# A change to a kernel

A Trainium2 kernel in raw Bass. Each change is traced through the code before it is run; then its result is given, and at the end why.

## The inputs

From the reference program:

~~~python
D_MODEL = 1024
BATCH = 1
SEQ = 256
DEPTH = 2
N_MIXERS = 2
N_A = (DEPTH + 1) // 2
N_B = DEPTH // 2
EPS = 1e-6
MLA_HEADS = 16
MLA_Q_LORA = 384
MLA_KV_LORA = 256
MLA_NOPE = 64
MLA_ROPE = 32
MLA_V = 64
MLA_IN = MLA_Q_LORA + MLA_KV_LORA + MLA_ROPE
ROPE_THETA = 10000.0
Q_BLOCK = 128
HG_HEADS = 8
HG_DK = 128
HG_DV = D_MODEL // HG_HEADS
HG_WIDTH = HG_HEADS * HG_DK
HG_VWIDTH = HG_HEADS * HG_DV
HG_IN = 2 * HG_WIDTH + 2 * HG_VWIDTH
HG_CHUNK = 64
D_FF = 3584
N_EXPERTS = 8
TOP_K = 2
D_FF_EXPERT = 3584
kernel_name = 'hybrid_mla_hgrn2_moe'
_drawn_inputs = setup_inputs
def setup_inputs(seed: int = 0) -> dict:
    key = jax.random.key(seed)
    ks = jax.random.split(key, 26)
    x = jax.random.normal(ks[0], (BATCH, SEQ, D_MODEL), jnp.float32)
    offset = jax.random.randint(ks[1], (BATCH, 1), 0, 1024, dtype=jnp.int32)
    positions = jnp.arange(SEQ, dtype=jnp.int32)[None, :] + offset
    return {
        'x': x,
        'positions': positions,
        'mix_norm': _gain(ks[2], (DEPTH, D_MODEL)),
        'ffn_norm': _gain(ks[3], (DEPTH, D_MODEL)),
        'final_norm': _gain(ks[4], (D_MODEL,)),
        'mla_w_in': _w(ks[5], (N_A, D_MODEL, MLA_IN), D_MODEL),
        'mla_q_norm': _gain(ks[6], (N_A, MLA_Q_LORA)),
        'mla_w_q_up': _w(ks[7], (N_A, MLA_Q_LORA, MLA_HEADS * (MLA_NOPE + MLA_ROPE)), MLA_Q_LORA),
        'mla_kv_norm': _gain(ks[8], (N_A, MLA_KV_LORA)),
        'mla_w_kv_up': _w(ks[9], (N_A, MLA_KV_LORA, MLA_HEADS * (MLA_NOPE + MLA_V)), MLA_KV_LORA),
        'mla_w_o': _w(ks[10], (N_A, MLA_HEADS * MLA_V, D_MODEL), MLA_HEADS * MLA_V),
        'hgrn_w_in': _w(ks[11], (N_B, D_MODEL, HG_IN), D_MODEL),
        'hgrn_lower_bounds': 0.5 * jax.random.normal(ks[12], (DEPTH, HG_WIDTH), jnp.float32),
        'hgrn_out_norm': _gain(ks[13], (N_B, HG_DV)),
        'hgrn_w_o': _w(ks[14], (N_B, HG_VWIDTH, D_MODEL), HG_VWIDTH),
        'ffn_w_gate': _w(ks[15], (N_A, D_MODEL, D_FF), D_MODEL),
        'ffn_w_up': _w(ks[16], (N_A, D_MODEL, D_FF), D_MODEL),
        'ffn_w_down': _w(ks[17], (N_A, D_FF, D_MODEL), D_FF),
        'moe_router': _w(ks[18], (N_B, D_MODEL, N_EXPERTS), D_MODEL),
        'moe_w_gate': _w(ks[19], (N_B, N_EXPERTS, D_MODEL, D_FF_EXPERT), D_MODEL),
        'moe_w_up': _w(ks[20], (N_B, N_EXPERTS, D_MODEL, D_FF_EXPERT), D_MODEL),
        'moe_w_down': _w(ks[21], (N_B, N_EXPERTS, D_FF_EXPERT, D_MODEL), D_FF_EXPERT),
    }
def setup_inputs(seed=0):
    import zlib
    import numpy as np
    out = dict(_drawn_inputs(seed))
    spreads = {}
    factors = {}
    for name, (base, spread) in spreads.items():
        noise = np.random.default_rng([zlib.crc32(name.encode()), seed]).standard_normal(out[name].shape)
        drawn = base * np.exp(spread * noise) if base else spread * noise
        out[name] = __import__('jax').numpy.asarray(drawn.astype(out[name].dtype))
    for name, factor in factors.items():
        out[name] = (out[name] * factor).astype(out[name].dtype)
    return out
~~~

## The kernel

This version passes the check below. Parts that the changes do not touch are left out, as marked.

~~~python
from contextlib import ExitStack
import numpy as np
import concourse.bass as bass
from concourse import mybir
F32 = mybir.dt.float32
F32R = mybir.dt.float32r
I32 = mybir.dt.int32
U32 = mybir.dt.uint32
ALU = mybir.AluOpType
ACT = mybir.ActivationFunctionType
AX = mybir.AxisListType
P = 128
D = 1024
SEQ = 256
TT = SEQ // P
KD = D // P
HALF = 512
EPS = 1e-6
HEADS, NOPE, ROPE, VD = 16, 64, 32, 64
QL, KVL = 384, 256
MLA_IN = QL + KVL + ROPE
QD = NOPE + ROPE
ROPE_THETA = 10000.0
HG, DK, CH = 8, 128, 64
NCH = SEQ // CH
FF = 3584
FB = FF // HALF
E = 8
RAW, SPLIT, CW = 6, 3, 2048
# ... lines 30 to 35 stand in the diff
C_O = C_KVUP + N_KVUP
C_FFN = C_O + N_O
C_DOWN = C_FFN + 4 * FB
# ... lines 39 to 42 left out
MAX_EXTRA = 3
MAX_ITEMS = E + MAX_EXTRA
def dense_chunks(w):
# ... lines 46 to 52 stand in the diff
    for b in range(FB):
        for m in ("ffn_w_gate", "ffn_w_up"):
            out += [rows(w[m][0], 4 * q, 4 * q + 4, b * HALF, (b + 1) * HALF) for q in range(2)]
    out += [rows(w["ffn_w_down"][0], 2 * k, 2 * k + 2) for k in range(2 * FB)]
    for b in (2, 3, 0, 1, 4, 5, 6, 7):
        out += [rows(w["hgrn_w_in"][0], 4 * q, 4 * q + 4, b * HALF, (b + 1) * HALF) for q in range(2)]
# ... lines 59 to 72 left out
def trunk(nc, w, out):
# ... lines 74 to 76 left out
    def sem(name):
        return ctx.enter_context(nc.semaphore(name))
    with ctx:
# ... lines 80 to 87 left out
        ident = sb("ident", [P, P])
        ss = sb("ss", [P, 2 * TT])
        rms = sb("rms", [P, 2 * TT])
        warm = sb("warm", [P, 2])
# ... lines 92 to 94 left out
        rstd = sb("rstd", [P, 2 * TT])
        bank = [ctx.enter_context(nc.psum_tensor(f"bank{i}", [P, HALF], F32)) for i in range(8)]
        raw_loaded = [sem(f"raw_loaded{i}") for i in range(RAW)]
        hi_ready, lo_ready, chunk_used = sem("hi_ready"), sem("lo_ready"), sem("chunk_used")
# ... lines 99 to 109 left out
        const_ready = sem("const_ready")
# ... lines 111 to 115 left out
        def dve_link(ins):
            steps["dve"] += 1
            ins.then_inc(dve_step, 1)
            nc.vector.wait_ge(dve_step, steps["dve"])
# ... lines 120 to 140 left out
        def split_hi(c, base=0, turn=0):
            n = width(c)
            nc.scalar.wait_ge(raw_loaded[c % RAW], turn + 16 * (c // RAW + 1))
            if c >= SPLIT:
                nc.scalar.wait_ge(chunk_used, base + (c - SPLIT + 1))
            nc.scalar.activation(w_hi[:, c % SPLIT, 0:n], w_raw[:, c % RAW, 0:n],
                                 ACT.Copy).then_inc(hi_ready, 1)
        def split_lo(c, base=0):
            n = width(c)
            nc.vector.wait_ge(hi_ready, base + (c + 1))
            nc.vector.tensor_tensor(w_lo[:, c % SPLIT, 0:n], w_raw[:, c % RAW, 0:n],
                                    w_hi[:, c % SPLIT, 0:n].bitcast(F32),
                                    ALU.subtract).then_inc(lo_ready, 1)
        def chunk_here(c, base=0):
            nc.tensor.wait_ge(lo_ready, base + (c + 1))
        def weights(c, k, n0, n1, n):
            return w_hi[:, c % SPLIT, k * n + n0:k * n + n1], w_lo[:, c % SPLIT, k * n + n0:k * n + n1]
        def mm3(o, a, b, start, stop):
            nc.tensor.matmul(o, a[0], b[0], start=start, stop=False)
            nc.tensor.matmul(o, a[0], b[1], start=False, stop=False)
            return nc.tensor.matmul(o, a[1], b[0], start=False, stop=stop)
        def tok(a, k, t):
            return a[0][:, k, t * P:(t + 1) * P], a[1][:, k, t * P:(t + 1) * P]
        hnT = (hnT_hi, hnT_lo)
# ... lines 165 to 172 left out
        def rng(lo, hi):
            return range(lo, hi)
        def warm_sqrt():
            nc.scalar.activation(warm[:, 1:2], warm[:, 0:1], ACT.Sqrt)
        def norm_act(k, t):
            if k == 0:
                nc.scalar.wait_ge(x_loaded[t], 16)
            elif k < 4:
                nc.scalar.wait_ge(h_added, 4 * (k - 1) + 2 * (t + 1))
            nc.scalar.activation(hn[:, t, :], h[:, t, :], ACT.Square,
                                 accum_out=ss[:, t:t + 1]).then_inc(sq_done, 1)
            nc.scalar.wait_ge(ms_ready, TT * k + t + 1)
            nc.scalar.activation(rms[:, t:t + 1], ss[:, t:t + 1], ACT.Sqrt).then_inc(rms_ready, 1)
# ... lines 186 to 198 left out
        def transpose_pe(k, b0, t):
            nc.tensor.wait_ge(hn_ready, TT * k + t + 1)
            for g in range(2):
                for j in range(4):
                    col = (4 * g + j) * P
# ... lines 204 to 208 left out
        def transpose_act(k, b0, t):
            for g in range(2):
                nc.scalar.wait_ge(nT_done, 4 * k + 2 * t + g + 1)
                nc.scalar.activation(hnT_hi[:, 4 * g:4 * g + 4, t * P:(t + 1) * P],
                                     bank4(b0 + 2 * t + g), ACT.Copy).then_inc(nT_hi_ready, 1)
        def transpose_dve(k, b0, t):
            for g in range(2):
                nc.vector.wait_ge(nT_hi_ready, 4 * k + 2 * t + g + 1)
                nc.vector.tensor_tensor(hnT_lo[:, 4 * g:4 * g + 4, t * P:(t + 1) * P],
                                        bank4(b0 + 2 * t + g),
                                        hnT_hi[:, 4 * g:4 * g + 4, t * P:(t + 1) * P].bitcast(F32),
                                        ALU.subtract).then_inc(nT_lo_ready, 1)
        def transposed(k, t, g):
            nc.tensor.wait_ge(nT_lo_ready, 4 * k + 2 * t + g + 1)
        def out_proj_pe(c0, n_chunks, src, b0, before=None, between=None):
            def products(q, t):
                if before:
                    before(q, t)
                for k in range(2):
                    kt = 2 * q + k
# ... lines 229 to 233 left out
            for q in range(n_chunks - 2):
# ... lines 235 to 237 left out
                last.then_inc(chunk_used, 1)
                if between:
                    between(q)
            for t in range(TT):
                for q in (n_chunks - 2, n_chunks - 1):
# ... lines 243 to 245 left out
                    if t == TT - 1:
                        last.then_inc(chunk_used, 1)
                if t == 0:
                    last.then_inc(out_done, 1)
        def residual_dve(stage, t, c_last, b0):
            if t == 0:
                nc.vector.wait_ge(out_done, stage + 1)
            else:
                nc.vector.wait_ge(chunk_used, c_last + 1)
            for n in range(2):
                part = h[:, t, n * HALF:(n + 1) * HALF]
# ... lines 257 to 272 left out
        with ph:
            qg = sb("qg", [P, QL], where=ph)
# ... lines 275 to 285 left out
            cqv = sb("cqv", [P, TT, MLA_IN], where=ph)
            krp = sb("krp", [P, TT, QD], where=ph)
            krT = sb("krT", [P, SEQ], where=ph)
            cT_hi = sb("cT_hi", [P, 5, SEQ], F32R, where=ph)
            cT_lo = sb("cT_lo", [P, 5, SEQ], F32R, where=ph)
            q_sb = sb("q_sb", [P, TT, HEADS * QD], where=ph)
            qT = sb("qT", [QD, HEADS, SEQ], where=ph)
            kT = sb("kT", [QD, HEADS, SEQ], where=ph)
            rt = sb("rt", [P, 4, HEADS * ROPE // 2], where=ph)
            nmax = sb("nmax", [P, 4, TT], where=ph)
            psum_ = sb("prob_sum", [P, 4, TT], where=ph)
            prcp = sb("prcp", [P, 4, TT], where=ph)
# ... lines 298 to 304 stand in the diff
            trig_ready = sem("trig_ready")
            red_ready = sem("red_ready")
            cq_squared = sem("cq_squared")
            krp_ready = sem("krp_ready")
# ... lines 309 to 314 stand in the diff
            cT_lo_ready = sem("cT_lo_ready")
            krT_ready = sem("krT_ready")
            kr_spread = sem("kr_spread")
            q_copied = sem("q_copied")
            q_roped = sem("q_roped")
            kn_done = sem("kn_done")
            kn_copied = sem("kn_copied")
            v_done = sem("v_done")
            v_copied = sem("v_copied")
            qT_done = sem("qT_done")
            qT_copied = sem("qT_copied")
# ... lines 326 to 342 left out
            def _(pool):
                nc.gpsimd.memset(warm[:], 1.0).then_inc(const_ready, 1)
                pool_link(nc.gpsimd.memset(ident[:], 0.0))
                nc.gpsimd.affine_select(out=ident[:], in_=ident[:], compare_op=ALU.not_equal, fill=1.0,
                                        base=0, pattern=[[-1, P]], channel_multiplier=1
                                        ).then_inc(const_ready, 1)
# ... lines 349 to 352 left out
                nc.gpsimd.memset(krp[:], 0.0).then_inc(const_ready, 1)
                pool_link(nc.gpsimd.memset(mask[:], 0.0))
                for b in (0, 2):
                    nc.gpsimd.affine_select(out=mask[:, b * P:(b + 1) * P], in_=mask[:, b * P:(b + 1) * P],
                                            compare_op=ALU.is_ge, fill=NEG, base=0, pattern=[[-1, P]],
                                            channel_multiplier=1).then_inc(const_ready, 1)
                nc.gpsimd.wait_ge(const_ready, 5)
                nc.gpsimd.wait_ge(krT_ready, 1)
                nc.gpsimd.tensor_copy(kT[NOPE:QD, :, :],
                                      krT[NOPE:QD, :].unsqueeze(1).broadcast_to([ROPE, HEADS, SEQ])
                                      ).then_inc(kr_spread, 1)
# ... lines 364 to 386 stand in the diff
                act.wait_ge(const_ready, 3)
                nc.scalar.activation(cos[:], absr[:], ACT.Sin, bias=halfpi[:], scale=-1.0
                                     ).then_inc(trig_ready, 1)
# ... lines 390 to 426 stand in the diff
                    else:
# ... lines 428 to 436 stand in the diff
                                         ACT.Copy).then_inc(qT_copied, 1)
# ... lines 438 to 444 stand in the diff
                    act.wait_ge(probT_done, i + 1)
                    if i >= PT:
                        act.wait_ge(pv_done, i - PT + 1)
                    nc.scalar.activation(probT[:, i % PT, :], bank[2 + i % 2][:, 0:3 * P], ACT.Copy
                                         ).then_inc(probT_copied, 1)
                def o_act(u):
# ... lines 451 to 459 stand in the diff
                    if i % 2 == 0 and i >= 2:
                        o_act(i // 2 - 1)
                o_act(HEADS // 2 - 1)
                split_hi(C_O + 3)
                warm_sqrt()
                split_hi(C_FFN)
            @block.vector
            def _(dve):
# ... lines 468 to 476 left out
                dve.wait_ge(const_ready, 3)
# ... lines 478 to 488 left out
                dve_link(nc.vector.scalar_tensor_tensor(ang[:], absr[:], -p2, turns[:], ALU.mult, ALU.add))
                dve_link(nc.vector.scalar_tensor_tensor(turns[:], absr[:], -p3, ang[:], ALU.mult, ALU.add))
                nc.vector.tensor_scalar(turns[:], turns[:], float(np.float32(np.pi)), -float(np.float32(np.pi)),
# ... lines 492 to 510 stand in the diff
                def rotate(dst, src, t, n):
                    hf = ROPE // 2
                    c = cos[:, t, :].unsqueeze(1).broadcast_to([P, n, hf])
                    s = sin[:, t, :].unsqueeze(1).broadcast_to([P, n, hf])
                    x1, x2 = src[:, :, 0:hf], src[:, :, hf:ROPE]
# ... lines 516 to 518 left out
                    nc.vector.tensor_tensor(tmp[2], x2, c, ALU.mult)
                    dve_link(nc.vector.tensor_tensor(tmp[3], x1, s, ALU.mult))
# ... lines 521 to 541 stand in the diff
                    last = rotate(part, part, t, HEADS)
# ... lines 543 to 569 stand in the diff
                    dve.wait_ge(oT_hi_ready, u + 1)
                    nc.vector.tensor_tensor(hnT_lo[:, u, :], bank[4 + u % 2][:, 0:SEQ],
                                            hnT_hi[:, u, :].bitcast(F32), ALU.subtract
                                            ).then_inc(oT_lo_ready, 1)
                for i in range(3):
# ... lines 575 to 580 stand in the diff
                        scores_dve(i + 3)
                    if i % 2 and i >= 3:
                        o_dve(i // 2 - 1)
                o_dve(HEADS // 2 - 1)
                split_lo(C_O + 3)
                split_lo(C_FFN)
                residual_and_norm_dve(0, C_O + N_O - 1, 0, 4)
            @block.tensor
            def _(pe):
# ... lines 590 to 633 stand in the diff
                    for a in range(2):
                        for k in range(N_KVUP):
                            wk = weights(C_KVUP + k, 0, (2 * u + a) * P, (2 * u + a + 1) * P, 0)
                            last = mm3(bank[6 + u % 2][:, a * SEQ:(a + 1) * SEQ], wk,
                                       (cT_hi[:, 3 + k, :], cT_lo[:, 3 + k, :]), k == 0, k == N_KVUP - 1)
                    last.then_inc(kn_done, 1)
                pe.wait_ge(q_copied, 6)
                for t in range(TT):
                    for n in range(2):
                        for k in range(N_KVUP):
                            wv = [x[:, (C_KVUP + k) % SPLIT, n * 1024:(n + 1) * 1024].rearrange(
                                "p (a b) -> p a b", a=8)[:, :, NOPE:NOPE + VD] for x in (w_hi, w_lo)]
                            last = mm3(bank[2 * t + n][:, :].rearrange("p (a b) -> p a b", a=8),
                                       tok(cT, 3 + k, t), wv, k == 0, k == N_KVUP - 1)
# ... lines 648 to 668 stand in the diff
                    sbank = bank[SB[i % 3]]
                    nc.tensor.matmul(sbank[:, 0:P], qT[:, i, 0:P], kT[:, i, 0:P], start=True, stop=True)
                    nc.tensor.matmul(sbank[:, P:3 * P], qT[:, i, P:SEQ], kT[:, i, :],
                                     start=True, stop=True).then_inc(score_done, 1)
                def prob_transposes(i):
                    pe.wait_ge(prob_ready, i + 1)
                    if i >= 2:
# ... lines 676 to 682 stand in the diff
                    u, r = i // 2, (i % 2) * VD
                    if i % 2 == 0 and u >= 2:
                        pe.wait_ge(oT_lo_ready, u - 1)
                    ob = bank[4 + u % 2]
                    nc.tensor.matmul(ob[r:r + VD, 0:SEQ], v_sb[:, 0, i * VD:(i + 1) * VD],
# ... lines 688 to 695 stand in the diff
                        scores(i + 3)
                    if i:
                        values(i - 1)
                def o_here(q, t):
                    if (q, t) == (0, 1):
                        values(HEADS - 1)
                    pe.wait_ge(oT_lo_ready, 2 * q + 2)
                pe.wait_ge(masked, HEADS)
                out_proj_pe(C_O, N_O, hnT, 0, o_here)
        ph = ExitStack()
        with ph:
# ... lines 707 to 720 left out
            def _(act):
# ... lines 722 to 724 left out
                nc.scalar.activation(rt_hi[:], rt_raw[:], ACT.Copy).then_inc(rt_hi_ready, 1)
                for c in rng(C_FFN + 1, C_FFN + 3):
                    split_hi(c)
                def silu_act(b):
                    act.wait_ge(chunk_used, C_FFN + 4 * b + 2)
# ... lines 730 to 733 left out
                def hid_act(b):
                    for t in range(TT):
                        act.wait_ge(hidT_done, TT * b + t + 1)
                        nc.scalar.activation(hidT_hi[:, 4 * b:4 * b + 4, t * P:(t + 1) * P], bank4(4 + t),
                                             ACT.Copy).then_inc(hidT_hi_ready, 1)
# ... lines 739 to 751 left out
            def _(dve):
# ... lines 753 to 757 left out
                def hid_dve(b):
                    for t in range(TT):
                        dve.wait_ge(silu_ready, TT * b + t + 1)
                        dve.wait_ge(chunk_used, C_FFN + 4 * b + 4)
# ... lines 762 to 765 left out
                def hidT_dve(b):
                    for t in range(TT):
                        dve.wait_ge(hidT_hi_ready, TT * b + t + 1)
                        part = slice(4 * b, 4 * b + 4), slice(t * P, (t + 1) * P)
                        nc.vector.tensor_tensor(hidT_lo[:, part[0], part[1]], bank4(4 + t),
                                                hidT_hi[:, part[0], part[1]].bitcast(F32),
                                                ALU.subtract).then_inc(hidT_lo_ready, 1)
# ... lines 773 to 785 left out
            def _(pe):
                transpose_pe(1, 4, 0)
                def stream(c0, b0):
                    for q in range(2):
                        chunk_here(c0 + q)
                        for t in range(TT):
# ... lines 792 to 794 left out
                            for k in range(4):
                                kt = 4 * q + k
                                last = mm3(bank[b0 + t][:, :], tok(hnT, kt, t),
                                           weights(c0 + q, k, 0, HALF, HALF), kt == 0, kt == KD - 1)
                        last.then_inc(chunk_used, 1)
# ... lines 800 to 827 left out
        with ph:
# ... lines 829 to 894 left out
            def _(pool):
# ... lines 896 to 901 left out
                for t in range(TT):
                    part = amask[:, t * P:(t + 1) * P]
# ... lines 904 to 908 left out
            def _(act):
# ... lines 910 to 918 left out
                nc.scalar.activation(lbs[:], lbt[:], ACT.Exp).then_inc(lbe_ready, 1)
                def evacuate(B):
                    act.wait_ge(chunk_used, C_HG + 2 * B + 2)
# ... lines 922 to 937 left out
                for B in range(8):
# ... lines 939 to 942 left out
                    if B == 3:
                        act.wait_ge(b_ready, 1)
                        nc.scalar.activation(g1[:], g2[:], ACT.Exp).then_inc(eb_ready, 1)
                    if B == 4:
                        act.wait_ge(bl_ready, 1)
                        nc.scalar.activation(g3[:], g3[:], ACT.Exp).then_inc(ebl_ready, 1)
                        last_b = g2[:, :, :].rearrange("p a s -> p (a s)").rearrange(
                            "p (n c) -> p n c", c=CH)[:, :, CH - 1]
                        nc.scalar.activation(dec[:], last_b, ACT.Exp).then_inc(dec_ready, 1)
                    if B == 5:
                        act.wait_ge(qd_ready, 1)
                        nc.scalar.activation(g1[:], g2[:], ACT.Exp, scale=-1.0).then_inc(enb_ready, 1)
# ... lines 955 to 972 left out
                for i in range(HG + 2):
                    if i < HG:
                        act.wait_ge(o_done, i + 1)
                        for t in range(TT):
                            nc.scalar.activation(o_sb[:, t, i * DK:(i + 1) * DK], bank[4 + i % 2][:, t * DK:(t + 1) * DK], ACT.Square,
                                                 accum_out=oss[:, i, t:t + 1]).then_inc(o_squared, 1)
# ... lines 979 to 988 left out
            def _(dve):
# ... lines 990 to 992 left out
                nc.vector.tensor_tensor(lbt[:, 1, :], lbs[:, 1, :], lbm[:], ALU.subtract).then_inc(lbd_ready, 1)
# ... lines 994 to 1004 left out
                def gate_gain(n):
                    for t in range(TT):
                        part = sg[:, t, n * HALF:(n + 1) * HALF].rearrange("p (a n) -> p a n", n=DK)
# ... lines 1008 to 1097 left out
            def _(pe):
                for t in range(TT):
                    transpose_pe(2, 4, t)
                for B in range(8):
# ... lines 1102 to 1117 left out
                    for q in range(2):
# ... lines 1119 to 1121 left out
                        for k in range(4):
                            kt = 4 * q + k
# ... lines 1124 to 1133 left out
                        last.then_inc(chunk_used, 1)
# ... lines 1135 to 1184 left out
                out_proj_pe(C_HGO, 4, hnT, 0, lambda q, t: pe.wait_ge(ohT_lo_ready, 2 * q + 2),
                            lambda q: head_transposes(HG - 2 + q))
        ph = ExitStack()
        with ph:
# ... lines 1189 to 1204 left out
            before = sb("before", [P, P], where=ph)
# ... lines 1206 to 1244 left out
            G, U_, T_, Y, X = (0, 1), 2, 3, (4, 5), (6, 7)
# ... lines 1246 to 1293 left out
            def _(act):
# ... lines 1295 to 1299 left out
                nc.scalar.activation(wts[:, :, 0:1], wts[:, :, 0:1], ACT.Exp).then_inc(e2_ready, 1)
# ... lines 1301 to 1308 left out
                with act.Fori(0, n) as i:
                    base, turn = PER_ITEM * i, TURN * i
                    def silu_of(b):
                        act.wait_ge(chunk_used, base + (C_MOE + (2 if b == 0 else 6 * b)))
# ... lines 1313 to 1315 left out
                    def hT_of(b):
                        act.wait_ge(hT_done, FB * i + (b + 1) + PRIMED)
                        if b >= 2:
                            act.wait_ge(chunk_used, base + (C_MOE + 6 * (b - 1) + 4))
                        else:
                            act.wait_ge(chunk_used, base + C_MOE)
# ... lines 1322 to 1348 left out
            def _(dve):
# ... lines 1350 to 1413 left out
                with dve.Fori(0, n) as i:
# ... lines 1415 to 1426 left out
                    for k in range(AHEAD + 1, PER_ITEM + AHEAD + 1):
# ... lines 1428 to 1442 left out
                        elif k == PER_ITEM + 1:
                            for g in range(2):
                                dve.wait_ge(y_hi_ready, 2 * i + (g + 1))
                                part = slice(g * HALF, (g + 1) * HALF)
# ... lines 1447 to 1450 left out
                            for g in range(2):
                                for t in range(TT):
                                    dve.wait_ge(scattered, 4 * i + (2 * g + t + 1) + PRIMED)
                                    part = h[:, t, g * HALF:(g + 1) * HALF]
# ... lines 1455 to 1460 left out
            def _(pe):
# ... lines 1462 to 1478 left out
                def gather(item_no):
                    pe.wait_ge(onehot_ready, item_no + 1)
                    for g in range(2):
                        for j in range(4):
                            for t in range(TT):
                                col = (4 * g + j) * P
# ... lines 1485 to 1576 left out
~~~

## The check

Each version is built for the chip and then run in the instruction-level simulator with its race detector on. The run must end, and the outputs must be finite and agree with the reference within bounds. A version can fail by a data race, a semaphore race, a deadlock, NaN or inf, wrong values, a read of memory that it has not written, or a refusal by the build. The simulator fills memory that was never written with NaN and refuses most reads of bytes that still belong to an earlier tile.

## Change 1, to the kernel above

~~~diff
--- before.py
+++ after.py
@@ -30,6 +30,7 @@
 AHEAD = 2
 NEG = -1e30
 N_IN, N_QUP, N_KVUP, N_O = 3, 3, 2, 4
+IN_ROWS = ((0, 2), (2, 5), (5, 8))
 C_IN = 0
 C_QUP = C_IN + N_IN
 C_KVUP = C_QUP + N_QUP
@@ -46,7 +47,7 @@
     def rows(m, k0, k1, n0=0, n1=None):
         v = m[k0 * P:k1 * P, :].rearrange("(k p) n -> p k n", p=P)
         return v[:, :, n0:(n1 if n1 is not None else m.shape[1])]
-    out = [rows(w["mla_w_in"][0], 0, 3), rows(w["mla_w_in"][0], 3, 6), rows(w["mla_w_in"][0], 6, 8)]
+    out = [rows(w["mla_w_in"][0], k0, k1) for k0, k1 in IN_ROWS]
     out += [rows(w["mla_w_q_up"][0], k, k + 1) for k in range(3)]
     out += [rows(w["mla_w_kv_up"][0], k, k + 1) for k in range(2)]
     out += [rows(w["mla_w_o"][0], 2 * k, 2 * k + 2) for k in range(4)]
@@ -298,7 +299,12 @@
             v_sb = hn
             PB, PT = 4, 3
             SB = (0, 1, 6)
-            prob = q_sb[:, 0, 0:PB * 3 * P].rearrange("p (a n) -> p a n", a=PB)
+            SPLIT_AT = (3, 6, 9)
+            CT = ((0, 2, 0), (2, 1, 1), (3, 2, 6))
+            prob3 = cqv[:, :, :].rearrange("p t n -> p (t n)")
+            def prob(i, n0, n1):
+                j = i % PB
+                return prob3[:, j * 3 * P + n0:j * 3 * P + n1] if j < 3 else q_sb[:, 0, n0:n1]
             probT = q_sb[:, 1, 0:PT * 3 * P].rearrange("p (a n) -> p a n", a=PT)
             small_loaded = sem("small_loaded")
             rope_ready = sem("rope_ready")
@@ -309,6 +315,9 @@
             krT_done = sem("krT_done")
             cq_ms = sem("cq_ms")
             cq_rms = sem("cq_rms")
+            rc_ready = sem("rc_ready")
+            cq_done = sem("cq_done")
+            q_done = sem("q_done")
             cn_ready = sem("cn_ready")
             cT_done = sem("cT_done")
             cT_hi_ready = sem("cT_hi_ready")
@@ -364,23 +373,23 @@
             @block.scalar
             def _(act):
                 load_gain(0, "mix_norm", 0)
+                act.wait_ge(const_ready, 1)
+                warm_sqrt()
+                for t in range(TT):
+                    norm_act(0, t)
+                split_hi(0)
+                for t in range(TT):
+                    transpose_act(0, 0, t)
                 nc.scalar.dma_start(pos_i[:], w["positions"].rearrange("b (t p) -> p (b t)", p=P),
                                     allow_slow_non_contiguous=True).then_inc(small_loaded, 16)
                 nc.scalar.dma_start(qg[:], w["mla_q_norm"].broadcast_to([P, QL])).then_inc(small_loaded, 16)
                 nc.scalar.dma_start(kvg[:], w["mla_kv_norm"].broadcast_to([P, KVL])
                                     ).then_inc(small_loaded, 16)
+                for c in rng(1, 3):
+                    split_hi(c)
                 load_gain(1, "ffn_norm", 0)
                 nc.scalar.dma_start(rt_raw[:], w["moe_router"][0].rearrange("(k p) e -> p k e", p=P)
                                     ).then_inc(rt_loaded, 16)
-                act.wait_ge(const_ready, 1)
-                warm_sqrt()
-                for t in range(TT):
-                    norm_act(0, t)
-                split_hi(0)
-                for t in range(TT):
-                    transpose_act(0, 0, t)
-                for c in rng(1, 3):
-                    split_hi(c)
                 act.wait_ge(red_ready, 1)
                 nc.scalar.activation(sin[:], turns[:], ACT.Sin).then_inc(trig_ready, 1)
                 act_link(nc.scalar.activation(absr[:], turns[:], ACT.Abs))
@@ -390,37 +399,42 @@
                 warm_sqrt()
                 for c in rng(3, 5):
                     split_hi(c)
+                for t in range(TT):
+                    act.wait_ge(cn_ready, t + 1)
+                    nc.scalar.activation(q_sb[:, t, 0:QL], bank[4 + t][:, 0:QL], ACT.Square,
+                                         accum_out=ss[:, 2 * t:2 * t + 1]).then_inc(cq_squared, 1)
+                def cT_act(b):
+                    act.wait_ge(cT_done, b + 1)
+                    k0, n, bk = CT[b]
+                    nc.scalar.activation(cT_hi[:, k0:k0 + n, :],
+                                         bank[bk][:, 0:n * SEQ].rearrange("p (j s) -> p j s", j=n),
+                                         ACT.Copy).then_inc(cT_hi_ready, 1)
+                cT_act(0)
+                cT_act(1)
                 act.wait_ge(chunk_used, C_IN + N_IN)
                 for t in range(TT):
-                    nc.scalar.activation(q_sb[:, t, 0:QL], bank[4 + 2 * t][:, 0:QL], ACT.Square,
-                                         accum_out=ss[:, 2 * t:2 * t + 1]).then_inc(cq_squared, 1)
-                    nc.scalar.activation(q_sb[:, t, QL:QL + KVL], bank[5 + 2 * t][:, 0:KVL], ACT.Square,
+                    nc.scalar.activation(q_sb[:, t, QL:QL + KVL], bank[6 + t][:, 0:KVL], ACT.Square,
                                          accum_out=ss[:, 2 * t + 1:2 * t + 2]).then_inc(cq_squared, 1)
                 act.wait_ge(cq_ms, 1)
                 nc.scalar.activation(rms[:], ss[:], ACT.Sqrt).then_inc(cq_rms, 1)
                 split_hi(5)
-                for b in range(3):
-                    act.wait_ge(cT_done, b + 1)
-                    n = 2 if b < 2 else 1
-                    nc.scalar.activation(cT_hi[:, 2 * b:2 * b + n, :],
-                                         bank[b][:, 0:n * SEQ].rearrange("p (j s) -> p j s", j=n),
-                                         ACT.Copy).then_inc(cT_hi_ready, 1)
                 split_hi(6)
+                cT_act(2)
                 act.wait_ge(krT_done, 1)
-                nc.scalar.activation(krT[NOPE:QD, :], bank[6][NOPE:QD, 0:SEQ], ACT.Copy
+                nc.scalar.activation(krT[NOPE:QD, :], bank[7][NOPE:QD, 0:SEQ], ACT.Copy
                                      ).then_inc(krT_ready, 1)
                 split_hi(7)
-                act.wait_ge(chunk_used, C_QUP + N_QUP)
+                act.wait_ge(q_done, 1)
+                act.wait_ge(rc_ready, 1)
                 for n in range(3):
-                    for t in range(TT):
-                        nc.scalar.activation(q_sb[:, t, n * HALF:(n + 1) * HALF], bank[2 * n + t][:, :],
-                                             ACT.Copy).then_inc(q_copied, 1)
+                    nc.scalar.activation(q_sb[:, 0, n * HALF:(n + 1) * HALF], bank[2 * n][:, :], ACT.Copy,
+                                         scale=rstd[:, 0:1]).then_inc(q_copied, 1)
                 for u in range(HEADS // 2):
                     act.wait_ge(kn_done, u + 1)
                     nc.scalar.activation(kT[0:NOPE, 2 * u:2 * u + 2, :],
                                          bank[6 + u % 2][0:NOPE, :].rearrange("p (a s) -> p a s", a=2),
                                          ACT.Copy).then_inc(kn_copied, 1)
-                split_hi(8)
+                nc.scalar.activation(warm[:, 1:2], warm[:, 0:1], ACT.Exp)
                 for g in range(4):
                     if g < 3:
                         act.wait_ge(v_done, g + 1)
@@ -428,9 +442,7 @@
                         act.wait_ge(chunk_used, C_KVUP + N_KVUP)
                     nc.scalar.activation(v_sb[:, g // 2, (g % 2) * HALF:(g % 2 + 1) * HALF], bank[g][:, :],
                                          ACT.Copy).then_inc(v_copied, 1)
-                for c in rng(9, 11):
-                    split_hi(c)
-                for u in range(HEADS // 2):
+                def qT_act(u):
                     act.wait_ge(qT_done, u + 1)
                     nc.scalar.activation(qT[:, 2 * u:2 * u + 2, :],
                                          bank[4 + u % 2][0:QD, :].rearrange("p (a s) -> p a s", a=2),
@@ -438,7 +450,7 @@
                 def exp_act(i):
                     act.wait_ge(max_ready, i + 1)
                     for t in range(TT):
-                        s = prob[:, i % PB, 0:P] if t == 0 else prob[:, i % PB, P:3 * P]
+                        s = prob(i, 0, P) if t == 0 else prob(i, P, 3 * P)
                         nc.scalar.activation(s, s, ACT.Exp, bias=nmax[:, i % PB, t:t + 1],
                                              accum_out=psum_[:, i % PB, t:t + 1]).then_inc(exp_done, 1)
                 def probT_act(i):
@@ -451,9 +463,15 @@
                     act.wait_ge(pv_done, 2 * u + 2)
                     nc.scalar.activation(hnT_hi[:, u, :], bank[4 + u % 2][:, 0:SEQ], ACT.Copy
                                          ).then_inc(oT_hi_ready, 1)
-                for i in range(3):
-                    exp_act(i)
+                for u in range(HEADS // 2 - 1):
+                    qT_act(u)
+                exp_act(0)
+                qT_act(HEADS // 2 - 1)
+                exp_act(1)
+                exp_act(2)
                 for i in range(HEADS):
+                    if i in SPLIT_AT:
+                        split_hi(C_O + SPLIT_AT.index(i))
                     probT_act(i)
                     if i + 3 < HEADS:
                         exp_act(i + 3)
@@ -492,19 +510,29 @@
                                         ALU.min, ALU.max).then_inc(red_ready, 1)
                 for c in rng(3, 5):
                     split_lo(c)
+                dve.wait_ge(cq_done, 1)
+                for t in range(TT):
+                    nc.vector.tensor_tensor(cqv[:, t, 0:QL], bank[4 + t][:, 0:QL], qg[:], ALU.mult
+                                            ).then_inc(cn_ready, 1)
+                def cT_dve(b):
+                    dve.wait_ge(cT_hi_ready, b + 1)
+                    k0, n, bk = CT[b]
+                    nc.vector.tensor_tensor(cT_lo[:, k0:k0 + n, :],
+                                            bank[bk][:, 0:n * SEQ].rearrange("p (j s) -> p j s", j=n),
+                                            cT_hi[:, k0:k0 + n, :].bitcast(F32), ALU.subtract
+                                            ).then_inc(cT_lo_ready, 1)
+                cT_dve(0)
+                cT_dve(1)
                 dve.wait_ge(cq_squared, 2 * TT)
                 sv = ss[:, :].rearrange("p (t a) -> p a t", a=2)
                 nc.vector.tensor_scalar(sv[:, 0, :], sv[:, 0, :], 1.0 / QL, EPS, ALU.mult, ALU.add)
                 nc.vector.tensor_scalar(sv[:, 1, :], sv[:, 1, :], 1.0 / KVL, EPS, ALU.mult, ALU.add
                                         ).then_inc(cq_ms, 1)
                 dve.wait_ge(cq_rms, 1)
-                dve_link(nc.vector.reciprocal(rstd[:], rms[:]))
-                for t in range(TT):
-                    nc.vector.scalar_tensor_tensor(cqv[:, t, 0:QL], bank[4 + 2 * t][:, 0:QL],
-                                                   rstd[:, 2 * t:2 * t + 1], qg[:], ALU.mult, ALU.mult
-                                                   ).then_inc(cn_ready, 1)
-                for t in range(TT):
-                    nc.vector.scalar_tensor_tensor(cqv[:, t, QL:QL + KVL], bank[5 + 2 * t][:, 0:KVL],
+                nc.vector.reciprocal(rstd[:], rms[:]).then_inc(rc_ready, 1)
+                dve.wait_ge(rc_ready, 1)
+                for t in range(TT):
+                    nc.vector.scalar_tensor_tensor(cqv[:, t, QL:QL + KVL], bank[6 + t][:, 0:KVL],
                                                    rstd[:, 2 * t + 1:2 * t + 2], kvg[:], ALU.mult, ALU.mult
                                                    ).then_inc(cn_ready, 1)
                 dve.wait_ge(trig_ready, 2)
@@ -521,21 +549,19 @@
                     nc.vector.tensor_tensor(dst[:, :, 0:hf], tmp[0], tmp[1], ALU.subtract)
                     return nc.vector.tensor_tensor(dst[:, :, hf:ROPE], tmp[2], tmp[3], ALU.add)
                 for t in range(TT):
-                    kr = bank[5 + 2 * t][:, KVL:KVL + ROPE].rearrange("p (a b) -> p a b", a=1)
+                    kr = bank[6 + t][:, KVL:KVL + ROPE].rearrange("p (a b) -> p a b", a=1)
                     last = rotate(krp[:, t:t + 1, NOPE:QD], kr, t, 1)
                     if t + 1 < TT:
                         dve_link(last)
                 last.then_inc(krp_ready, 1)
                 split_lo(5)
-                for b in range(3):
-                    dve.wait_ge(cT_hi_ready, b + 1)
-                    n = 2 if b < 2 else 1
-                    nc.vector.tensor_tensor(cT_lo[:, 2 * b:2 * b + n, :],
-                                            bank[b][:, 0:n * SEQ].rearrange("p (j s) -> p j s", j=n),
-                                            cT_hi[:, 2 * b:2 * b + n, :].bitcast(F32), ALU.subtract
-                                            ).then_inc(cT_lo_ready, 1)
-                for c in rng(6, 8):
-                    split_lo(c)
+                split_lo(6)
+                cT_dve(2)
+                split_lo(7)
+                dve.wait_ge(chunk_used, C_QUP + N_QUP)
+                for n in range(3):
+                    nc.vector.tensor_scalar(q_sb[:, 1, n * HALF:(n + 1) * HALF], bank[2 * n + 1][:, :],
+                                            rstd[:, 2:3], None, ALU.mult).then_inc(q_copied, 1)
                 dve.wait_ge(q_copied, 6)
                 for t in range(TT):
                     part = q_sb[:, t, :].rearrange("p (a b) -> p a b", a=HEADS)[:, :, NOPE:QD]
@@ -543,27 +569,26 @@
                     if t + 1 < TT:
                         dve_link(last)
                 last.then_inc(q_roped, 1)
-                for c in rng(8, 11):
-                    split_lo(c)
                 def scores_dve(i):
                     dve.wait_ge(score_done, i + 1)
                     if i == 0:
+                        dve.wait_ge(const_ready, 5)
+                    if i == 3:
                         dve.wait_ge(qT_done, HEADS // 2)
-                        dve.wait_ge(const_ready, 5)
                     if i >= PB:
                         dve.wait_ge(probT_done, i - PB + 1)
-                    nc.vector.scalar_tensor_tensor(prob[:, i % PB, :], bank[SB[i % 3]][:, 0:3 * P],
+                    nc.vector.scalar_tensor_tensor(prob(i, 0, 3 * P), bank[SB[i % 3]][:, 0:3 * P],
                                                    float(np.float32(QD ** -0.5)), mask[:],
                                                    ALU.mult, ALU.add).then_inc(masked, 1)
                     dve.wait_ge(masked, i + 1)
-                    nc.vector.tensor_reduce(nmax[:, i % PB, 0:1], prob[:, i % PB, 0:P], AX.X, ALU.max, negate=True)
-                    nc.vector.tensor_reduce(nmax[:, i % PB, 1:2], prob[:, i % PB, P:3 * P], AX.X, ALU.max,
+                    nc.vector.tensor_reduce(nmax[:, i % PB, 0:1], prob(i, 0, P), AX.X, ALU.max, negate=True)
+                    nc.vector.tensor_reduce(nmax[:, i % PB, 1:2], prob(i, P, 3 * P), AX.X, ALU.max,
                                             negate=True).then_inc(max_ready, 1)
                 def probs_dve(i):
                     dve.wait_ge(exp_done, TT * (i + 1))
                     dve_link(nc.vector.reciprocal(prcp[:, i % PB, :], psum_[:, i % PB, :]))
                     for t in range(TT):
-                        s = prob[:, i % PB, 0:P] if t == 0 else prob[:, i % PB, P:3 * P]
+                        s = prob(i, 0, P) if t == 0 else prob(i, P, 3 * P)
                         last = nc.vector.tensor_scalar(s, s, prcp[:, i % PB, t:t + 1], None, ALU.mult)
                     last.then_inc(prob_ready, 1)
                 def o_dve(u):
@@ -575,6 +600,8 @@
                     scores_dve(i)
                 probs_dve(0)
                 for i in range(HEADS):
+                    if i in SPLIT_AT:
+                        split_lo(C_O + SPLIT_AT.index(i))
                     if i + 1 < HEADS:
                         probs_dve(i + 1)
                     if i + 3 < HEADS:
@@ -590,44 +617,61 @@
                 pe.wait_ge(const_ready, 2)
                 transpose_pe(0, 0, 0)
                 transpose_pe(0, 0, 1)
-                for c in range(N_IN):
+                for c, (k0, k1) in enumerate(IN_ROWS):
                     chunk_here(C_IN + c)
-                    tiles = range(3 * c, min(3 * c + 3, KD))
-                    for t in range(TT):
-                        transposed(0, t, tiles[-1] // 4)
-                        for kt in tiles:
-                            for part, (n0, n1) in enumerate(((0, QL), (QL, MLA_IN))):
-                                last = mm3(bank[4 + 2 * t + part][:, 0:n1 - n0], tok(hnT, kt, t),
-                                           weights(c, kt - 3 * c, n0, n1, MLA_IN), kt == 0, kt == KD - 1)
+                    def latents(t, part):
+                        n0, n1 = ((0, QL), (QL, MLA_IN))[part]
+                        transposed(0, t, (k1 - 1) // 4)
+                        for kt in range(k0, k1):
+                            last = mm3(bank[4 + 2 * part + t][:, 0:n1 - n0], tok(hnT, kt, t),
+                                       weights(c, kt - k0, n0, n1, MLA_IN), kt == 0, kt == KD - 1)
+                        return last
+                    if c < N_IN - 1:
+                        for t in range(TT):
+                            for part in range(2):
+                                last = latents(t, part)
+                    else:
+                        for part in range(2):
+                            for t in range(TT):
+                                last = latents(t, part)
+                            if part == 0:
+                                last.then_inc(cq_done, 1)
                     last.then_inc(chunk_used, 1)
-                for b in range(3):
-                    pe.wait_ge(cn_ready, TT if b == 0 else 2 * TT)
-                    for j in range(2 if b < 2 else 1):
+                def c_transposes(b):
+                    k0, n, bk = CT[b]
+                    for j in range(n):
                         for t in range(TT):
-                            col = (2 * b + j) * P
-                            last = nc.tensor.transpose(bank[b][:, j * SEQ + t * P:j * SEQ + (t + 1) * P],
-                                                       cqv[:, t, col:col + P], ident[:])
+                            last = nc.tensor.transpose(bank[bk][:, j * SEQ + t * P:j * SEQ + (t + 1) * P],
+                                                       cqv[:, t, (k0 + j) * P:(k0 + j + 1) * P], ident[:])
                     last.then_inc(cT_done, 1)
+                pe.wait_ge(cn_ready, TT)
+                c_transposes(0)
+                c_transposes(1)
                 cT = (cT_hi, cT_lo)
                 for c in range(N_QUP):
                     chunk_here(C_QUP + c)
-                    pe.wait_ge(cT_lo_ready, 1 if c < 2 else 2)
                     if c == 0:
-                        pe.wait_ge(cT_lo_ready, 3)
+                        pe.wait_ge(cT_lo_ready, 2)
+                        pe.wait_ge(cq_squared, TT)
+                    if c == 2:
                         pe.wait_ge(cn_ready, 2 * TT)
                         pe.wait_ge(krp_ready, 1)
+                        c_transposes(2)
+                        for t in range(TT):
+                            last = nc.tensor.transpose(bank[7][0:QD, t * P:(t + 1) * P], krp[:, t, :], ident[:])
+                        last.then_inc(krT_done, 1)
                     for t in range(TT):
                         for n in range(3):
                             last = mm3(bank[2 * n + t][:, :], tok(cT, c, t),
                                        weights(C_QUP + c, 0, n * HALF, (n + 1) * HALF, HEADS * QD),
                                        c == 0, c == N_QUP - 1)
+                        if (c, t) == (2, 0):
+                            last.then_inc(q_done, 1)
                     last.then_inc(chunk_used, 1)
-                for t in range(TT):
-                    last = nc.tensor.transpose(bank[6][0:QD, t * P:(t + 1) * P], krp[:, t, :], ident[:])
-                last.then_inc(krT_done, 1)
                 chunk_here(C_KVUP + 1)
+                pe.wait_ge(cT_lo_ready, 3)
                 for u in range(HEADS // 2):
-                    if u == 0:
+                    if u == 1:
                         pe.wait_ge(krT_ready, 1)
                     if u >= 2:
                         pe.wait_ge(kn_copied, u - 1)
@@ -648,21 +692,6 @@
                         if (t, n) != (1, 1):
                             last.then_inc(v_done, 1)
                 last.then_inc(chunk_used, 2)
-                pe.wait_ge(q_roped, 1)
-                for u in range(HEADS // 2):
-                    if u >= 2:
-                        pe.wait_ge(qT_copied, u - 1)
-                    for a in range(2):
-                        for t in range(TT):
-                            col = (2 * u + a) * QD
-                            last = nc.tensor.transpose(
-                                bank[4 + u % 2][0:QD, a * SEQ + t * P:a * SEQ + (t + 1) * P],
-                                q_sb[:, t, col:col + QD], ident[:])
-                    last.then_inc(qT_done, 1)
-                pe.wait_ge(kr_spread, 1)
-                pe.wait_ge(kn_copied, HEADS // 2)
-                pe.wait_ge(qT_copied, HEADS // 2)
-                pe.wait_ge(v_copied, 4)
                 def scores(i):
                     if i >= 3:
                         pe.wait_ge(masked, i - 2)
@@ -676,7 +705,7 @@
                         pe.wait_ge(probT_copied, i - 1)
                     for j in range(3):
                         last = nc.tensor.transpose(bank[2 + i % 2][:, j * P:(j + 1) * P],
-                                                   prob[:, i % PB, j * P:(j + 1) * P], ident[:])
+                                                   prob(i, j * P, (j + 1) * P), ident[:])
                     last.then_inc(probT_done, 1)
                 def values(i):
                     pe.wait_ge(probT_copied, i + 1)
@@ -688,8 +717,24 @@
                                      probT[:, i % PT, 0:SEQ], start=True, stop=False)
                     nc.tensor.matmul(ob[r:r + VD, P:SEQ], v_sb[:, 1, i * VD:(i + 1) * VD],
                                      probT[:, i % PT, SEQ:3 * P], start=False, stop=True).then_inc(pv_done, 1)
-                for i in range(3):
-                    scores(i)
+                pe.wait_ge(q_roped, 1)
+                for u in range(HEADS // 2):
+                    if u >= 2:
+                        pe.wait_ge(qT_copied, u - 1)
+                    for a in range(2):
+                        for t in range(TT):
+                            col = (2 * u + a) * QD
+                            last = nc.tensor.transpose(
+                                bank[4 + u % 2][0:QD, a * SEQ + t * P:a * SEQ + (t + 1) * P],
+                                q_sb[:, t, col:col + QD], ident[:])
+                    last.then_inc(qT_done, 1)
+                    if u == HEADS // 2 - 3:
+                        pe.wait_ge(kr_spread, 1)
+                        pe.wait_ge(kn_copied, HEADS // 2)
+                        pe.wait_ge(v_copied, 4)
+                    if u >= HEADS // 2 - 3:
+                        scores(u - (HEADS // 2 - 3))
+                pe.wait_ge(qT_copied, HEADS // 2)
                 for i in range(HEADS):
                     prob_transposes(i)
                     if i + 3 < HEADS:
~~~

### Trace

1. Hunks in order.
- `IN_ROWS` replaces the 3/3/2 row split of `mla_w_in` by 2/3/3.
- `prob` moves from `q_sb[:, 0]` to `cqv` (slots 0 to 2), with slot 3 in `q_sb[:, 0, 0:384]`. `SPLIT_AT` and `CT` appear.
- New semaphores: `rc_ready`, `cq_done`, `q_done`.
- ACT: small DMAs are issued after the first transposes. The q latent is squared early. `cT_act` uses banks 0, 1, 6 and krT uses bank 7. ACT evacuates only the even q banks, with a scale. Splits 8 to 10 move into the head loop, and `exp_act(0)` comes before the last `qT_act`.
- DVE: unnormalised q latent times gain, `cT_dve`, odd q banks scaled by `rstd[:, 2:3]`, splits moved, `qT_done` wait moved to i == 3.
- PE: latents go to bank 4 + 2*part + t, the c and krT transposes are placed around q-up, and scores 0 to 2 go among the last q transposes.

2. Chunk shapes. Widths become 2*672 = 1344, 2016 and 2016, all within CW = 2048. `weights(c, kt - k0, ...)` indexes 0..1, 0..2, 0..2. `width` is left out, so its source is not visible. The `transposed` group is (k1-1)//4 = 0, 1, 1: rows 0-1 need group 0, and rows 2-4 and 5-7 need group 1. Both t wait, so this closes.

3. Moved DMAs. `pos_i`, `qg` and `kvg` are issued after `transpose_act(0, 0, t)`, which needs DVE's norm and PE. Would DVE wait on `small_loaded` before finishing that norm? The DVE lines 468-476 and 478-488 are left out. The printed trig work comes after `dve.wait_ge(const_ready, 3)`, and nothing printed shows an earlier wait. The order among the three DMAs is unchanged.

4. Latents. Banks 4,5 (q) and 6,7 (kv) do not meet the hidden-state transposes in 0..3. In the last chunk, part 0 finishes for both t and then increments `cq_done` once, while PE goes on in banks 6 and 7. The Trainium skill's TensorE page says matmuls complete in program order, so `cq_done` covers banks 4 and 5. DVE reads bank 4, then 5. ACT squares bank 4 after `cn_ready` 1, while DVE may be in bank 5, and bank 5 after 2. The two readers never share a bank.

5. First c transposes. PE waits `cn_ready` 2, then writes bank 0 (cqv columns 0:256) and bank 1 (256:384). The earlier users of banks 0 and 1 ended by the `nT_lo_ready` waits. ACT copies, DVE subtracts after `cT_hi_ready` b+1, and `cT_lo_ready` reaches 2. Blocks 0, 1, 2 are what q-up chunks c = 0, 1, 2 read.

6. q-up writes banks 0..5. Banks 0 and 1 are freed by `cT_lo_ready` 2. Banks 4 and 5 are freed by `cq_squared` TT: ACT's first two increments are exactly those squares, and DVE's reads precede them through `cn_ready`. Closed by `pe.wait_ge(cq_squared, TT)`.

7. kv half. ACT squares banks 6 and 7 after `chunk_used` 3, bringing `cq_squared` to 4. DVE then makes ms, ACT the root, DVE the reciprocal into `rstd`, with `rc_ready` 1 waited by DVE itself before the scalar operand is read. The kv writes bring `cn_ready` to 4, and the rope reads columns 256:288 of banks 6 and 7. At c == 2 PE waits `cn_ready` 4 and `krp_ready` 1 before transposing into bank 6 (blocks 3, 4 from columns 384:640) and bank 7 (krT). The open sums are in banks 0..5, so no flags are disturbed.

8. Cycle around q-up? PE c=2 needs `lo_ready` 6, which needs `split_hi(5)` after `cq_rms`, and that needs latents, squares and the first c transposes with their copies, all ahead of q-up. `split_hi(6)` needs `chunk_used` 4, `split_hi(7)` needs 5, given by c=0 and c=1. ACT `cT_act(2)` needs `cT_done` 3 from the start of c=2. DVE runs split_lo 5, 6, `cT_dve(2)`, split_lo 7, then waits `chunk_used` 6. Each wait points backward, so there is no cycle.

9. q evacuation. `q_done` fires after c=2, t=0, when banks 0, 2, 4 are complete and PE is in 1, 3, 5. ACT reads 0, 2, 4 with `rstd[:, 0:1]` after `rc_ready`. DVE reads 1, 3, 5 after `chunk_used` 6 with `rstd[:, 2:3]`. ss columns are 2t for q and 2t+1 for kv, so columns 0 and 2 are right for tokens t = 0 and 1. Scaling each token row after a linear product gives the same q. A `[P,1]` scale pointer is a legal ACTIVATE operand by the Trainium skill's ScalarE page.
ACT's old square scratch in `q_sb[:, 1]` precedes DVE's write through `cq_squared` 4. `q_copied` now has two producers: could a wait be met by the wrong ones? Both waits ask 6 and only 3+3 exist, so all are needed.

10. kv-up. u=0 writes bank 6 after `cT_lo_ready` 3, and u=1 writes bank 7 after `krT_ready` 1. The values go to banks 0..3 after `q_copied` 6. `chunk_here(7)` covers chunk 6. All closed.

11. Early scores. At u=5, PE has waited `qT_copied` 4, so heads 0..7 are in `qT`. Then `kr_spread`, `kn_copied` 8 and `v_copied` 4 are waited before scores(0) in bank 0. scores(1) at u=6 uses bank 1 and scores(2) at u=7 bank 6, last read by the kn copy. The q transposes alternate banks 4 and 5, freed by `q_copied` 6 and then `qT_copied` u-1.
ACT reaches `exp_act(0)` after `qT_act(6)`. It needs score 0, issued before PE's u=6 step; u=7 needs `qT_copied` 6, already given. No deadlock.

12. New prob storage. Three slots take 1152 of cqv's 1344 columns. Their last reader is the PE transpose of c=2, before `score_done` 1 in PE order. Slot 3 overwrites `q_sb[:, 0, 0:384]` while q transposes might still read it? `if i == 3: dve.wait_ge(qT_done, HEADS // 2)` closes that. probT in `q_sb[:, 1]` is first written after `probT_done` 1, issued behind all q transposes. For i >= 4 the reuse waits `probT_done` i-3. `values(0)` writes bank 4 after PE's `qT_copied` 8.

13. Moved splits. C_O = 8, so i = 3, 6, 9 split chunks 8, 9, 10 needing `chunk_used` 6, 7, 8; kv-up's +2 already gave 8. DVE at i=3 blocks in split_lo(8) until ACT enters i=3. ACT's i=2 needs `exp_act(5)` (masked at DVE i=2) and `o_act(0)` (`values(1)`, PE i=2). At i=6 ACT needs scores_dve(8) from DVE i=5 and `o_act(1)` from `values(3)`. At i=9 it needs scores_dve(11) from DVE i=8. None waits on the blocked DVE step. hi and lo counts stay in chunk order, and chunk 11 still follows at the end.

14. Weighing. No printed line gives a fault. The unseen points are `width` and the place of DVE's `small_loaded` wait. The riskiest new access is slot 3 of `prob` over live q data, closed by the `qT_done` wait at i == 3. The forecast is that this version passes.

Verdict before the run: it passes the check (chance of passing: 84 in 100).

### Result

The version passed the check.

## Why change 1 passed

A near version failed with a data race:

~~~text
PsumBankConflict: PSUM bank conflict (core 0): DVE READ(bank4) and the earlier Activation READ(bank4) both use PSUM bank 4, partitions 0-31, and nothing orders them: the earlier instruction is Activation instruction #25 and engine DVE is only synchronized with Activation instructions through #24.
Prior Instruction I-173 : ACT Activation wait:S[cq_done]>=1 out=[dt.float32@q_sb_set:[[3072, 128], [1, 384]], dt.float32@ss_set:[[4, 128], [1, 1]]] in=[dt.float32@bank4_set:[[512, 128], [1, 384]], 0, 1, 0] func=ActivationFunctionType.Square  update:S[cq_squared]++1
[cut]
~~~

From that version to this one:

~~~diff
--- before.py
+++ after.py
@@ -400,6 +400,6 @@
                 for c in rng(3, 5):
                     split_hi(c)
-                act.wait_ge(cq_done, 1)
-                for t in range(TT):
+                for t in range(TT):
+                    act.wait_ge(cn_ready, t + 1)
                     nc.scalar.activation(q_sb[:, t, 0:QL], bank[4 + t][:, 0:QL], ACT.Square,
                                          accum_out=ss[:, 2 * t:2 * t + 1]).then_inc(cq_squared, 1)
~~~

The easiest place to break is the unnormalised q latent. VectorE multiplies `bank[4 + t][:, 0:QL]` by `qg` and ScalarE squares the same bank. Both only read, but the Trainium skill's PSUM page (PSUM — Partial Sum Buffer) says two different engines on one bank and quadrant collide, reads against reads included.

The line that keeps it right is `act.wait_ge(cn_ready, t + 1)`. VectorE's product on bank 4 makes `cn_ready` 1, and only then does ScalarE square bank 4, while VectorE may be in bank 5. Bank 5 follows at 2.

The near version had a single `act.wait_ge(cq_done, 1)` before the loop. VectorE also waits only for `cq_done` there, so one increment released both engines onto bank 4. The message names that pair: I-173, the `Square` with `wait:S[cq_done]>=1` reading bank4, against a DVE read of bank4 that nothing orders. That the DVE read is the multiply by `qg` is likely, since its instruction is cut.

Later uses hold too: `pe.wait_ge(cq_squared, TT)` keeps q-up out of banks 4 and 5 until both squares end.

On a chip. No chip run of this version is shown, and a pass in the simulator leaves that open.

The trace in hindsight. The forecast was right. Step 4 decided it: it treated two reads of one bank as a conflict and closed it with the per-tile `cn_ready` order, exactly where the near version failed. Step 14 named slot 3 of `prob` as the riskiest access instead; its closing line, `dve.wait_ge(qT_done, HEADS // 2)`, does hold. Steps 2 and 3 rested partly on left-out lines, `width` and the place of VectorE's `small_loaded` wait; the pass settles both for the simulator. It also bears out the steps that found no cycle, 8, 11 and 13.

To carry over. When a change lets ScalarE and VectorE both read the same PSUM bank, check that one engine's read waits for the other's completion, bank by bank; a shared wait on the matmul that produced the data orders neither reader against the other.
